# A change to a kernel

A Trainium2 kernel in raw Bass. Each change is traced through the code before it is run; then its result is given, and at the end why.

## The inputs

From the reference program:

~~~python
D_MODEL = 1024
BATCH = 1
SEQ = 256
DEPTH = 2
D_MIX = D_MODEL
POOL_WIDTH = D_MIX // 4
POOL_WINDOWS = (2, 4, 8, 16)
POOL_GROUP = POOL_WIDTH // len(POOL_WINDOWS)
QK_NOPE = 128
QK_ROPE = 64
V_HEAD = 128
ATTN_WIDTH = D_MIX - POOL_WIDTH
N_HEADS = ATTN_WIDTH // V_HEAD
Q_LORA = 384
KV_LORA = 256
IN_WIDTH = POOL_WIDTH + Q_LORA + KV_LORA + QK_ROPE
ROPE_THETA = 10000.0
Q_BLOCK = 128
N_EXPERTS = 64
TOP_K = 8
N_GROUPS = 8
TOPK_GROUPS = 4
D_EXPERT = D_MODEL // 4
ROUTED_SCALE = 2.5
DISPATCH_BLOCK = 256
DEEPNORM_ALPHA = (2.0 * DEPTH) ** 0.25
DEEPNORM_BETA = (8.0 * DEPTH) ** -0.25
LN_EPS = 1e-5
RMS_EPS = 1e-6
kernel_name = "hybrid_pool_mla_moe_deepnorm_adaln"
_drawn_inputs = setup_inputs
def setup_inputs(seed: int = 0) -> dict:
    key = jax.random.key(seed)
    ks = jax.random.split(key, 26)
    L, D, E, F = DEPTH, D_MODEL, N_EXPERTS, D_EXPERT
    def nrm(k, shape, scale):
        return jax.random.normal(k, shape, jnp.float32) * scale
    return {
        "x": nrm(ks[0], (BATCH, SEQ, D), 1.0),
        "c": nrm(ks[1], (BATCH, D), 1.0),
        "positions": (jnp.arange(SEQ, dtype=jnp.int32)[None, :]
                      + jax.random.randint(ks[2], (BATCH, 1), 0, 4096, dtype=jnp.int32)),
        "w_ada": nrm(ks[3], (L, D, 6 * D), D ** -0.5),
        "b_ada": nrm(ks[4], (L, 6 * D), 0.01),
        "w_in": nrm(ks[5], (L, D, IN_WIDTH), D ** -0.5),
        "q_norm_g": 1.0 + nrm(ks[6], (L, Q_LORA), 0.01),
        "kv_norm_g": 1.0 + nrm(ks[7], (L, KV_LORA), 0.01),
        "w_uq": nrm(ks[8], (L, Q_LORA, N_HEADS * (QK_NOPE + QK_ROPE)), Q_LORA ** -0.5),
        "w_ukv": nrm(ks[9], (L, KV_LORA, N_HEADS * (QK_NOPE + V_HEAD)), KV_LORA ** -0.5),
        "w_pool": nrm(ks[10], (L, len(POOL_WINDOWS), POOL_GROUP, POOL_GROUP), POOL_GROUP ** -0.5),
        "pool_scale": 1.0 + nrm(ks[11], (L, POOL_WIDTH), 0.1),
        "w_out": nrm(ks[12], (L, D_MIX, D), DEEPNORM_BETA * D_MIX ** -0.5),
        "ln1_g": 1.0 + nrm(ks[13], (L, D), 0.01),
        "ln1_b": nrm(ks[14], (L, D), 0.01),
        "w_router": nrm(ks[15], (L, D, E), D ** -0.5),
        "router_bias": nrm(ks[16], (L, E), 0.01),
        "w_exp_gate": nrm(ks[17], (L, E, D, F), D ** -0.5),
        "w_exp_up": nrm(ks[18], (L, E, D, F), D ** -0.5),
        "w_exp_down": nrm(ks[19], (L, E, F, D), DEEPNORM_BETA * F ** -0.5),
        "w_sh_gate": nrm(ks[20], (L, D, F), D ** -0.5),
        "w_sh_up": nrm(ks[21], (L, D, F), D ** -0.5),
        "w_sh_down": nrm(ks[22], (L, F, D), DEEPNORM_BETA * F ** -0.5),
        "ln2_g": 1.0 + nrm(ks[23], (L, D), 0.01),
        "ln2_b": nrm(ks[24], (L, D), 0.01),
    }
def setup_inputs(seed=0):
    import zlib
    import numpy as np
    out = dict(_drawn_inputs(seed))
    spreads = {}
    factors = {'q_norm_g': 7.072, 'kv_norm_g': 4.11}
    for name, (base, spread) in spreads.items():
        noise = np.random.default_rng([zlib.crc32(name.encode()), seed]).standard_normal(out[name].shape)
        drawn = base * np.exp(spread * noise) if base else spread * noise
        out[name] = __import__('jax').numpy.asarray(drawn.astype(out[name].dtype))
    for name, factor in factors.items():
        out[name] = (out[name] * factor).astype(out[name].dtype)
    return out
~~~

## The kernel

This version passes the check below. Parts that the changes do not touch are left out, as marked.

~~~python
from contextlib import ExitStack
import numpy as np
import concourse.bass as bass
from concourse import mybir
P = 128
F32 = mybir.dt.float32
F32R = mybir.dt.float32r
I32 = mybir.dt.int32
ALU = mybir.AluOpType
ACT = mybir.ActivationFunctionType
AX_X = mybir.AxisListType.X
NT = 2
T = NT * P
D = 1024
KT = D // P
L = 2
assert L == 2
WINDOWS = (2, 4, 8, 16)
POOL = 256
QL, KVL, ROPE, NOPE, VH = 384, 256, 64, 128, 128
HALF = ROPE // 2
H = 6
INW = POOL + QL + KVL + ROPE
HW = INW // 2
QW = NOPE + ROPE
E, NG, TOPG, TOPK = 64, 8, 4, 8
F = 256
FT = F // P
PAIR_UNIT = P // 2
QUAD_UNIT = P // 4
RING = 4
SLOTS = 6
HEAD = 2
FORCED = (4, 2)
CYCLES = 10
CYCLE = 6
NROUNDS = HEAD + 2 * CYCLES
assert 2 * HEAD + CYCLES * CYCLE == E
PAIR_RANKS = ((0, 2, 16, 4, 14, 6, 8, 10, 18, 12, 20, 22), (0, 18, 16, 4, 10, 6, 8, 14, 2, 12, 20, 22))
QUAD_RANKS = ((44, 56, 60, 40, 32, 52, 48, 24, 28, 36), (28, 56, 60, 40, 32, 52, 48, 44, 24, 36))
ALPHA = (2.0 * L) ** 0.25
LN_EPS, RMS_EPS = 1e-5, 1e-6
ROUTED = 2.5
SCALE = float(QW) ** -0.5
NEG = -1e30
ADA_W = 2048
ADA_BUFS = 4
ADA_JOBS = ((None, 0, 8), (None, 24, 32))
NEXT_JOB = 16
CHUNKS = 4
CHUNK_W = 2 * D // CHUNKS
P0_W = KT * CHUNK_W
WIN_ORDER = (5, 6, 7, 0, 1, 2, 3, 4)
TWO_PI_PARTS = (6.28125, 0.0019350051879882812, 3.0199159819567396e-07)
MAGIC = 12582912.0
SLOT_W = 3 * KT * F
W2_W = 3456
B0 = 1
MAXB = B0 + L * ((HEAD + CYCLES) * (T // PAIR_UNIT) + CYCLES * (T // QUAD_UNIT))
C_ID = 0
C_MASK = C_ID + P
C_UP = C_MASK + 3 * P
C_ONE = C_UP + P
C_IOTA = C_ONE + P
C_FREQ = C_IOTA + PAIR_UNIT
C_LT = C_FREQ + HALF
C_KEY = C_LT + NG * NG
C_KEYC = C_KEY + L * E
C_NUM = C_KEYC + L
C_ORDER = C_NUM + 1
C_WEIGHT = C_ORDER + L * E
C_STEP = C_WEIGHT + E
C_SEL = C_STEP + T // QUAD_UNIT
C_SEL4 = C_SEL + 1
C_N = C_SEL4 + 4
# ... lines 76 to 116 left out
def decoder_trunk(nc, x, c, positions, w_ada, b_ada, w_in, q_norm_g, kv_norm_g, w_uq, w_ukv, w_pool,
                  pool_scale, w_out, ln1_g, ln1_b, w_router, router_bias, w_exp_gate, w_exp_up,
                  w_exp_down, w_sh_gate, w_sh_up, w_sh_down, ln2_g, ln2_b, consts_dram, band_dram, out):
    mod_dram = nc.dram_tensor("mod_rows", (L, 6 * D), F32, kind="Internal").ap()
    ds = bass.ds
    with ExitStack() as ctx:
        ctx.enter_context(nc.allow_non_contiguous_dma(reason="short vectors laid on partitions"))
        def sb(name, cols, dt=F32, rows=P):
            return ctx.enter_context(nc.sbuf_tensor(name, [rows, cols], dt))
        def sem(name):
            return ctx.enter_context(nc.semaphore(name))
# ... lines 128 to 133 left out
        scat = ctx.enter_context(nc.sbuf_tensor("scat", [P, T + 2 * D + NT * P], F32R))
        idg = ctx.enter_context(nc.sbuf_tensor("idg", [P, 8 + P + 8], F32R))
# ... lines 136 to 151 left out
        xT3 = xT.rearrange("p (k t) -> p k t", k=KT)
# ... lines 153 to 159 left out
        router3 = router_sb[:, :].rearrange("p (k e) -> p k e", k=KT)
# ... lines 161 to 170 left out
        def part_w(s, first, n):
            tensor, base = slot_at[s]
            return tensor[:, base + first:base + first + n]
        def gate_w(s):
            return part_w(s, 0, KT * F).rearrange("p (k f) -> p k f", k=KT)
        def up_w(s):
            return part_w(s, KT * F, KT * F).rearrange("p (k f) -> p k f", k=KT)
        def down_w(s):
            return part_w(s, 2 * KT * F, KT * F).rearrange("p (k d) -> p k d", k=FT)
# ... lines 180 to 182 left out
        def p0_chunk(c):
            base = c * P0_W if c < 3 else 2 * SLOT_W + NT * INW
            return ring[:, base:base + P0_W].rearrange("p (k h n) -> p k h n", k=KT, h=2)
# ... lines 186 to 188 left out
        def carve(n):
            at[0] += n
            return ring[:, at[0] - n:at[0]]
# ... lines 192 to 210 left out
        PT = temp[:, 768:1536].rearrange("p (b n) -> p b n", b=2)
        junk = temp[:, 1536:1536 + QL]
        mt = [0]
        def moe(n):
            mt[0] += n
            return w2[:, mt[0] - n:mt[0]]
        hTb = moe(KT * P).rearrange("p (k n) -> p k n", k=KT)
        ST = scat[:, 0:T]
        y_hi, y_lo = scat[:, T:T + D], scat[:, T + D:T + 2 * D]
        S = scat[:, T + 2 * D:].rearrange("p (j n) -> p j n", j=NT)
# ... lines 221 to 223 left out
        mid = moe(F)
        midT = moe(FT * P).rearrange("p (k n) -> p k n", k=FT)
        R = moe(NT * E).rearrange("p (j e) -> p j e", j=NT)
        ghl_at = w2_at + 4 * mt[0]
        moe(2 * NT * E)
        G2 = nc.alloc_sbuf_tensor_at("G2", [P, 2 * NT * E], F32R, offset=ghl_at)[:, :].rearrange("p (s j e) -> p s j e", s=2, j=NT)
        TW = 8 + P
# ... lines 231 to 233 left out
        gslot = moe(1)
        shmid = acc0[:, 3 * 512:4 * 512].rearrange("p (k t) -> p k t", k=FT)
        rbias = moe(E)
        assert mt[0] <= W2_W, mt
        shsil = temp[:, 1536:2048]
        def rt(i, n=NT * E):
            return temp[:, i:i + n]
        score = rt(0).rearrange("p (j e) -> p j e", j=NT)
        choice = rt(128).rearrange("p (j e) -> p j e", j=NT)
        top2 = rt(256)
# ... lines 244 to 247 left out
        G = rt(256).rearrange("p (j e) -> p j e", j=NT)
# ... lines 249 to 275 left out
        mx = small[:, 60:72].rearrange("p (h s) -> p h s", h=H)
        nmx = small[:, 72:84].rearrange("p (h s) -> p h s", h=H)
        sm = small[:, 84:96].rearrange("p (h s) -> p h s", h=H)
        rsm = small[:, 96:108].rearrange("p (h s) -> p h s", h=H)
        ubase = small[0:1, 108:109]
        cs = sb("cs", NT * ROPE)
        cosv = cs[:, 0:NT * HALF].rearrange("p (j r) -> p j r", j=NT)
        sinv = cs[:, NT * HALF:].rearrange("p (j r) -> p j r", j=NT)
        c8 = temp[0:KT, 0:P]
        gb16 = temp[0:2 * KT, P:2 * P]
        ang = temp[:, 512:512 + NT * HALF].rearrange("p (j r) -> p j r", j=NT)
        turns = temp[:, 576:576 + NT * HALF].rearrange("p (j r) -> p j r", j=NT)
        red = temp[:, 640:640 + NT * HALF].rearrange("p (j r) -> p j r", j=NT)
        ps = ctx.enter_context(nc.psum_tensor("ps", [P, 8, 512], F32))
        acc3 = ps[:, 0:4, :].rearrange("p (j h) n -> p j h n", j=NT)
        MOD_BANK = (None, 6, 7)
        LAT_BANK = (4, 5, 7)
        X2_BANK = ((4, 5), (5, 7))
        JOB_BANK = (2, 3, 4, 5, 7)
        B_F, B_T, B_0, B_1 = 4, 5, 6, 7
        P0_COL = 448
        names = """consts_in x_in c_in pos_in eps_set cT_done c32_ready bias_in mod_val_ready acc0_zeroed acc0_bias_in mod1_summed
        p0_done p0_columns modl_ready mod_written n2_ready rope_ready layer_ready xT_done xT_ready proj_done
        projA_ready projD_ready ssq_ready std_ready lat_ready krp_ready band_in tm_done tm_ready lat_done latT_ready
        krT_done krT_ready vec_in wpool_in pool_done pool_ready jobs_done jobsA_ready jobsD_ready uq_in ukv_in qr_ready
        qrT_done qrT_ready scores_done s_ready exp_ready probs_ready pT_done PT_ready pv_done pv_ready wout_in mix_done
        rows1_in rows2_in ln_stats ln_std cols_in t_ready h2A_ready h2D_ready first_link gates_ready table_warm
        back_done order_read bias_zeroed p0_summed otab_ready x1_ready x2_ready sum2_ready nmu2_ready var2_ready
        std2_ready part2_ready h2T_done router_in rbias_in logits_done esc_ready sh_up_done R_ready shsil_ready
        shmid_ready sel_ready sh_gate_done rank_done table_ready sh_landed gate_done S_ready gath_done hT_ready gu_done
        sil_ready mid_ready midT_done midT_ready down_done ST_done ST_ready y0_ready y1_ready scat_done sh_free
        out_done ang_ready hi_ready place_ready order_done rc_ready ident_ready gates_split hi_copied hx_ready G_ready
        gT_done dve_link waits_passed dist_ready""".split()
        s = {n: sem(n) for n in names}
        ada_landed = [sem(f"ada_landed{i}") for i in range(ADA_BUFS)]
        ada_used = [sem(f"ada_used{i}") for i in range(ADA_BUFS)]
        p0_landed = [sem(f"p0_landed{i}") for i in range(CHUNKS * 2)]
        win_landed = [sem(f"win_landed{i}") for i in range(CHUNKS)]
        gu_landed = [[sem(f"gu_landed{half}_{i}") for i in range(SLOTS // 2)] for half in range(2)]
        down_landed = [sem(f"down_landed{i}") for i in range(SLOTS // 2)]
        def passed(eng):
            eng.sem_inc(s["waits_passed"], 1)
        def btab_value(eng, r):
            return eng.value_load(btab[0:1, ds(r, 1)], min_val=B0, max_val=MAXB)
        def blocks(eng, r):
            begin = btab_value(eng, r)
            return begin, btab_value(eng, r + 1)
        def placed(eng, place):
            return eng.value_load(otab[0:1, ds(place, 1)], min_val=0, max_val=E - 1)
        block = ctx.enter_context(nc.Block())
        def start_counts(eng, counts="", twice="", ones=()):
            for n in counts.split():
                eng.sem_inc(s[n], B0)
            for n in twice.split():
                eng.sem_inc(s[n], 2 * B0)
            for one in ones:
                eng.sem_inc(one, 1)
        @block.sync
        def _(sp):
# ... lines 335 to 340 left out
            def ada_tiles(l, part, kts):
                for kt in kts:
                    n = ADA_JOBS[l][part] + kt
                    sp.wait_ge(ada_used[n % ADA_BUFS], n // ADA_BUFS + 1)
                    src = w_ada[ds(l, 1), kt * P:(kt + 1) * P, part * ADA_W:(part + 1) * ADA_W]
                    sp.dma_start(ada[n % ADA_BUFS], src.rearrange("a p (g n) -> p (a g) n", g=4)).then_inc(ada_landed[n % ADA_BUFS], 16)
            def next_tiles(kts):
                for kt in kts:
                    n = NEXT_JOB + kt
                    sp.wait_ge(ada_used[n % ADA_BUFS], n // ADA_BUFS + 1)
                    src = w_ada[1:2, kt * P:(kt + 1) * P, 0:ADA_W]
                    sp.dma_start(ada_at[n % ADA_BUFS], src.rearrange("a p n -> p (a n)")).then_inc(ada_landed[n % ADA_BUFS], 16)
            def ada_bias(l, part):
                sp.wait_ge(s["bias_zeroed"], l + 1)
                src = b_ada[ds(l, 1), part * ADA_W:(part + 1) * ADA_W]
                sp.dma_start(mod_bias[part][0:P:32, :], src.rearrange("a (g n) -> (a g) n", g=4)).then_inc(s["bias_in"], 16)
            def store_mod(l, part):
                sp.wait_ge(s["mod_val_ready"], l * 2 + part)
                dst = mod_dram[ds(l, 1), part * ADA_W:(part + 1) * ADA_W].rearrange("a (g n) -> (a g) n", g=4)
                sp.dma_start(dst, mod_val[part][0:P:32, :]).then_inc(s["mod_written"], 16)
            def lay(w, l):
                return w[ds(l, 1)]
            def load_gate_up(l, half, slots, experts):
                dst, w = ((gate_w, w_exp_gate), (up_w, w_exp_up))[half]
                for slot, e in zip(slots, experts):
                    src = w[ds(l, 1), ds(e, 1)].rearrange("a b (p k) f -> p (a b k) f", k=KT)
                    sp.dma_start(dst(slot), src).then_inc(gu_landed[half][slot // 2], 16)
            def load_down(l, slots, experts):
                for slot, e in zip(slots, experts):
                    sp.dma_start(down_w(slot), w_exp_down[ds(l, 1), ds(e, 1)].rearrange("a b (p k) d -> p (a b k) d", k=FT)).then_inc(down_landed[slot // 2], 16)
            def row(dst, src, sm_):
                sp.dma_start(dst, src.to_broadcast([P, D])).then_inc(sm_, 16)
            def load_w_in(l, first, end, piece):
                src = lay(w_in, l).rearrange("a (k p) n -> p (a k) n", p=P)
                sp.dma_start(win3[:, first:end, :], src[:, first:end, :]).then_inc(win_landed[piece], 16)
            def vectors(l):
                sp.dma_start(colv[:, 0:3], lay(q_norm_g, l).rearrange("a (k p) -> p (a k)", p=P)).then_inc(s["vec_in"], 16)
                sp.dma_start(colv[:, 3:5], lay(kv_norm_g, l).rearrange("a (k p) -> p (a k)", p=P)).then_inc(s["vec_in"], 16)
                sp.dma_start(colv[:, 5:7], lay(pool_scale, l).rearrange("a (k p) -> p (a k)", p=P)).then_inc(s["vec_in"], 16)
            def load_pool(l):
                for g in range(2):
                    sp.dma_start(wpool3[:, g, :], w_pool[ds(l, 1), 2 * g:2 * g + 2].rearrange("a g c d -> (a g c) d")).then_inc(s["wpool_in"], 16)
            def load_uq(l):
                sp.dma_start(uq3, lay(w_uq, l).rearrange("a (k p) n -> p (a k) n", p=P)).then_inc(s["uq_in"], 16)
            def load_ukv(l):
                sp.dma_start(ukv3, lay(w_ukv, l).rearrange("a (k p) n -> p (a k) n", p=P)).then_inc(s["ukv_in"], 16)
# ... lines 387 to 391 left out
            for l in range(L):
                def mod_row(dst, m, sm_):
                    row(dst, mod_dram[ds(l, 1), m * D:(m + 1) * D], sm_)
# ... lines 395 to 433 left out
                def load_w_out(first, end):
                    src = lay(w_out, l).rearrange("a (k p) n -> p (a k) n", p=P)
                    sp.dma_start(wout3[:, first:end, :], src[:, first:end, :]).then_inc(s["wout_in"], 16)
# ... lines 437 to 440 left out
                ada_tiles(l, 2, (0, 1, 2, 3))
                sp.dma_start(router3, lay(w_router, l).rearrange("a (p k) e -> p (a k) e", k=KT)).then_inc(s["router_in"], 16)
                row(lng_row, lay(ln1_g, l), s["rows1_in"])
                row(lnb_row, lay(ln1_b, l), s["rows1_in"])
# ... lines 445 to 466 left out
                sp.wait_ge(s["pv_ready"], (l + 1) * H)
                sp.dma_start(gate_w(3), lay(w_sh_gate, l).rearrange("a (p k) f -> p (a k) f", k=KT)).then_inc(s["sh_landed"], 16)
                sp.dma_start(up_w(3), lay(w_sh_up, l).rearrange("a (p k) f -> p (a k) f", k=KT)).then_inc(s["sh_landed"], 16)
                sp.dma_start(down_w(3), lay(w_sh_down, l).rearrange("a (k p) d -> p (a k) d", p=P)).then_inc(s["sh_landed"], 16)
# ... lines 471 to 549 left out
        def _(pe):
# ... lines 551 to 558 left out
            pe.wait_ge(s["c32_ready"], 1)
            def keep_busy(bank, n, width=512):
                for _ in range(n):
                    mm(ps[:, bank, 0:width], ident, steady[:, 0:width], start=True, stop=True)
            def modulation(l, part, kts):
                for kt in kts:
                    n = ADA_JOBS[l][part] + kt
                    pe.wait_ge(ada_landed[n % ADA_BUFS], (n // ADA_BUFS + 1) * 16)
                    passed(pe)
                    for g in range(4):
                        last = mm(ps[32 * g:32 * g + 32, MOD_BANK[part], :], c32v[:, kt, :], ada[n % ADA_BUFS][:, g, :],
                                  start=kt == 0, stop=kt == KT - 1)
                    last.then_inc(ada_used[n % ADA_BUFS], 1)
            def project_in(kt, j, first, end):
                for half in range(2):
                    last = mm(ps[:, 2 * j + half, 0:HW], xT3[:, kt, j * P:(j + 1) * P],
                              win3[:, kt, half * HW:(half + 1) * HW], start=first, stop=end)
                if end:
                    last.then_inc(s["proj_done"], 1)
            loads = [0] * (SLOTS // 2)
            for l in range(L):
                if l == 0:
                    def turn_x(c):
                        if c >= 2:
                            pe.wait_ge(s["xT_ready"], 2 * (c - 1))
                        for kt in (2 * c, 2 * c + 1):
                            for j in range(NT):
                                last = tr(ps[:, 4 + c % 2, (kt % 2) * T + j * P:(kt % 2) * T + (j + 1) * P],
                                          x3[:, j, kt * P:(kt + 1) * P], ident)
                        last.then_inc(s["xT_done"], 1)
# ... lines 589 to 592 left out
                    def turn_chunk(c):
                        pe.wait_ge(s["p0_done"], c + 1)
                        for i in range(2):
                            for h in range(2):
                                at_col = c * CHUNK_W + h * CHUNK_W // 2 + i * P
                                last = mm(ps[:, 7, h * KT + 2 * c + i:h * KT + 2 * c + i + 1], acc0[:, at_col:at_col + P],
                                          ones[:, 0:1], start=True, stop=True)
                        last.then_inc(s["p0_columns"], 1)
# ... lines 601 to 614 left out
                    def turn_x2(j):
                        pe.wait_ge(s["n2_ready"], j + 1)
                        if j:
                            pe.wait_ge(s["xT_ready"], 2 * KT)
                        tv = t3[:, j, :].rearrange("p (k q) -> p k q", k=KT)
                        for upper_half in (1, 0):
                            for k in range(4):
                                last = tr(ps[:, X2_BANK[j][upper_half], k * P:(k + 1) * P], tv[:, 4 * upper_half + k, :], ident)
                            last.then_inc(s["xT_done"], 1)
# ... lines 624 to 664 left out
                def job_bank(n):
                    if n in (5, 6):
                        pe.wait_ge(s["jobsD_ready"], l * 2 + n - 4)
                    elif n >= 7:
                        pe.wait_ge(s["jobsA_ready"], l * 10 + n - 6)
                    return ps[:, JOB_BANK[n % 5], :]
# ... lines 671 to 721 left out
                def turn_probs(h):
                    pe.wait_ge(s["probs_ready"], l * H + h + 1)
                    for i in range(3):
                        last = tr(ps[:, h, i * P:(i + 1) * P], sP[:, h % 2, i * P:(i + 1) * P], ident)
                    last.then_inc(s["pT_done"], 1)
# ... lines 727 to 747 left out
                def mix(j, half):
                    for kt in range(KT):
                        last = mm(acc3[:, j, half, :], xT3[:, kt, j * P:(j + 1) * P],
                                  wout3[:, kt, half * 512:(half + 1) * 512], start=kt == 0, stop=kt == KT - 1)
                    last.then_inc(s["mix_done"], 1)
                def turn_normed(j):
                    pe.wait_ge(s["t_ready"], l * NT + j + 1)
                    tv = t3[:, j, :].rearrange("p (q k) -> p k q", k=KT)
                    for kt in range(KT):
                        tr(ps[:, 4 + kt // 2, (kt % 2) * T + j * P:(kt % 2) * T + (j + 1) * P],
                           tv[:, kt, :], ident).then_inc(s["h2T_done"], 1)
                mix(0, 0)
                mix(0, 1)
                pe.wait_ge(s["mod_val_ready"], (l + 1) * 2)
                mix(1, 0)
                turn_normed(0)
                mix(1, 1)
                if l == 0:
                    pe.wait_ge(s["p0_done"], CHUNKS + 1)
                    for g in range(4):
                        last = mm(ps[32 * g:32 * g + 32, 0, :], ones[:, 0:32], acc0[:, g * 512:(g + 1) * 512], start=True, stop=True)
                    last.then_inc(s["p0_summed"], 1)
                keep_busy(1, 6 if l == 0 else 4)
                turn_normed(1)
                def shared(w, bank, f, kts=range(KT)):
                    for kt in kts:
                        last = mm(ps[:, bank, f * T:(f + 1) * T], w[:, kt, f * P:(f + 1) * P], xT3[:, kt, :],
                                  start=kt == 0, stop=kt == KT - 1)
                    return last
                pe.wait_ge(s["h2A_ready"], (l + 1) * KT)
                pe.wait_ge(s["router_in"], (l + 1) * 16)
                pe.wait_ge(s["sh_landed"], (l + 1) * 48)
                for kt in range(KT):
                    pe.wait_ge(s["h2D_ready"], l * KT + kt + 1)
                    for j in range(NT):
                        last = mm(ps[:, 1 + j, 0:E], xT3[:, kt, j * P:(j + 1) * P], router3[:, kt, :],
                                  start=kt == 0, stop=kt == KT - 1)
                    if kt == KT - 1:
                        last.then_inc(s["logits_done"], 1)
                    shared(gate_w(3), 3, 0, (kt,))
                shared(gate_w(3), 3, 1).then_inc(s["sh_gate_done"], 1)
                pe.wait_ge(s["esc_ready"], l + 1)
                shared(up_w(3), 2, 0)
                for j in range(NT):
                    for half in range(2):
                        for k in range(4):
                            last = tr(ps[:, 4 + 2 * j + half, k * P:(k + 1) * P],
                                      xT3[:, 4 * half + k, j * P:(j + 1) * P], ident)
                        last.then_inc(s["back_done"], 1)
                pe.wait_ge(s["sel_ready"], l + 1)
                mm(ps[:, 0, 0:E], upper, sel[:, 0, :], start=True, stop=True)
                mm(ps[:, 0, E:2 * E], ones, sel[:, 0, :], start=True, stop=False)
                mm(ps[:, 0, E:2 * E], upper, sel[:, 1, :], start=False, stop=True)
                for j in range(NT):
                    mm(ps[0:E, 0, 2 * E:3 * E], ones[:, 0:E], sel[:, j, :], start=j == 0, stop=j == 1)
                for j in range(NT):
                    last = mm(ps[0:E, 0, 3 * E:3 * E + 1], sel[:, j, :], ones[:, 0:1], start=j == 0, stop=j == 1)
                last.then_inc(s["rank_done"], 1)
                if l == 0:
                    for i in range(4):
                        last = mm(ps[:, 1, P0_COL + i:P0_COL + 2 * KT:4], acc0[:, i * P:(i + 1) * P], one_of_4, start=True, stop=True)
                    last.then_inc(s["p0_columns"], 1)
                shared(up_w(3), 2, 1, range(4))
                pe.wait_ge(s["place_ready"], l + 1)
                passed(pe)
                mm(ps[0:1, 0, 4 * E:5 * E], ecol[0:E, 2:3], place[0:E, :], start=True, stop=True)
                mm(ps[0:1, 0, 5 * E:6 * E], const[0:E, C_NUM:C_NUM + 1], place[0:E, :], start=True, stop=True).then_inc(s["order_done"], 1)
                shared(up_w(3), 2, 1, range(4, KT)).then_inc(s["sh_up_done"], 1)
                def gather(half):
                    q = slice(half * 512, (half + 1) * 512)
                    for j in range(NT):
                        for part in (hx_hi, hx_lo):
                            last = mm(ps[:, B_0 + half, :], S[:, j, :], part[:, j, q],
                                      start=j == 0 and part is hx_hi, stop=j == NT - 1 and part is hx_lo)
                    last.then_inc(s["gath_done"], 1)
                def turn_gathered(b, half):
                    pe.wait_ge(s["G_ready"], (b + l) * 2 + half + 1)
                    passed(pe)
                    for k in range(4):
                        c = 4 * half + k
                        last = tr(ps[:, B_1 - half, k * P:(k + 1) * P], G_sb[:, c * P:(c + 1) * P], ident)
                    last.then_inc(s["gT_done"], 1)
                def turned(b):
                    for j in range(NT):
                        last = mm(ps[:, B_T, j * TW:(j + 1) * TW], S[:, j, :], turn_by[j], start=True, stop=True)
                    last.then_inc(s["ST_done"], 1)
                b0 = B0 if l == 0 else total
                pe.wait_ge(s["S_ready"], b0 + 2 * l + 1)
                pe.wait_ge(s["hx_ready"], (l + 1) * 4)
# ... lines 837 to 841 left out
                for j in reversed(range(NT)):
                    if j == 0:
# ... lines 844 to 852 left out
                        passed(pe)
                    for f in range(FT):
                        for half in range(2):
                            last = mm(acc3[:, j, half, :], shmid[:, f, j * P:(j + 1) * P],
                                      down_w(3)[:, f, half * 512:(half + 1) * 512], start=f == 0, stop=f == FT - 1)
                last.then_inc(s["sh_free"], 1)
                pe.wait_ge(s["table_ready"], l + 2)
                passed(pe)
                end = btab_value(pe, 0)
                for rd in range(NROUNDS):
                    if rd < HEAD:
                        pairs = (rd,)
                    else:
                        pairs = (2, 0) if (rd - HEAD) % 2 == 0 else (1,)
                    slots = [2 * q + g for q in pairs for g in range(2)]
                    for q in pairs:
# ... lines 869 to 874 left out
                    with pe.Fori(begin, end) as b:
# ... lines 876 to 878 left out
                        def project(weights, bank):
                            for kt in range(KT):
                                for g, k in enumerate(slots):
                                    last = mm(ps[unit * g:unit * g + unit, bank, 0:F], hTb[:, kt, unit * g:unit * g + unit],
                                              weights(k)[:, kt, :], start=kt == 0, stop=kt == KT - 1)
                            return last
                        project(gate_w, B_F).then_inc(s["gate_done"], 1)
                        for q in pairs:
                            pe.wait_ge(gu_landed[1][q], loads[q] * 32)
# ... lines 888 to 898 left out
                        def down(half, bank):
                            for f in range(FT):
                                for g, k in enumerate(slots):
                                    last = mm(ps[unit * g:unit * g + unit, bank, :], midT[:, f, unit * g:unit * g + unit],
                                              down_w(k)[:, f, half * 512:(half + 1) * 512], start=f == 0, stop=f == FT - 1)
                            last.then_inc(s["down_done"], 1)
# ... lines 905 to 929 left out
        def _(act):
            fn = nc.scalar.activation
            tables = [0]
            def table_for(function):
                act.wait_ge(s["table_warm"], tables[0])
                fn(warm, eps_ln, function).then_inc(s["table_warm"], 1)
                tables[0] += 1
            start_counts(act, "sil_ready", "hT_ready G_ready")
            act.wait_ge(s["eps_set"], 1)
            act.wait_ge(s["cT_done"], 1)
            fn(c32v, ps[:, 4, 0:KT].unsqueeze(2).to_broadcast([P, KT, 32]), ACT.Silu).then_inc(s["c32_ready"], 1)
            act.wait_ge(s["ang_ready"], 1)
            fn(sinv, ang, ACT.Sin)
            fn(cosv, red, ACT.Sin).then_inc(s["rope_ready"], 1)
            for l in range(L):
                if l == 0:
                    table_for(ACT.Sqrt)
                    for kt in range(KT):
                        act.wait_ge(s["xT_done"], kt // 2 + 1)
                        act.wait_ge(s["modl_ready"], kt // 2 + 1)
                        fn(xT3[:, kt, :], ps[:, 4 + kt // 2 % 2, (kt % 2) * T:(kt % 2 + 1) * T], ACT.Identity,
                           scale=modl[:, KT + kt:KT + kt + 1], bias=modl[:, kt:kt + 1]).then_inc(s["xT_ready"], 1)
                else:
                    table_for(ACT.Sqrt)
                    for j in range(NT):
# ... lines 955 to 957 left out
                        for i, kt in enumerate(WIN_ORDER):
                            if i in (0, 3):
                                act.wait_ge(s["xT_done"], CHUNKS + 2 * j + (1 if i == 0 else 2))
                            fn(xT3[:, kt, j * P:(j + 1) * P], ps[:, X2_BANK[j][kt // 4], (kt % 4) * P:(kt % 4 + 1) * P], ACT.Identity,
                               scale=modl[:, KT + kt:KT + kt + 1], bias=modl[:, kt:kt + 1]).then_inc(s["xT_ready"], 1)
                act.wait_ge(s["proj_done"], l * NT + 1)
                fn(proj3[:, 0, :].rearrange("p (b n) -> p b n", b=2), ps[:, 0:2, 0:HW], ACT.Copy).then_inc(s["projA_ready"], 1)
                if l:
                    act.wait_ge(s["x2_ready"], NT)
                for j in range(NT):
                    act.wait_ge(s[("projA_ready", "projD_ready")[j]], l + 1)
                    n = l * 4 + 2 * j
                    fn(junk, proj3[:, j, POOL:POOL + QL], ACT.Square, scale=float(QL) ** -0.5,
                       accum_out=ssq[:, j, 0:1]).then_inc(s["ssq_ready"], 1)
                    act.wait_ge(s["ssq_ready"], n + 1)
                    fn(junk[:, 0:KVL], proj3[:, j, POOL + QL:POOL + QL + KVL], ACT.Square, scale=float(KVL) ** -0.5,
                       accum_out=ssq[:, j, 1:2]).then_inc(s["ssq_ready"], 1)
                    act.wait_ge(s["ssq_ready"], n + 2)
                    fn(rms[:, j, :], ssq[:, j, :], ACT.Sqrt, bias=eps_rms).then_inc(s["std_ready"], 1)
                table_for(ACT.Exp)
                act.wait_ge(s["vec_in"], (l + 1) * 48)
                for k in range(5):
                    act.wait_ge(s["lat_done"], l * 3 + k // 2 + 1)
                    fn(latT3[:, k, :], ps[:, LAT_BANK[k // 2], (k % 2) * T:(k % 2 + 1) * T], ACT.Copy,
                       scale=colv[:, k:k + 1]).then_inc(s["latT_ready"], 1)
                act.wait_ge(s["krT_done"], l + 1)
                fn(krT3, ps[:, 0, :].rearrange("p (v t) -> p v t", v=2), ACT.Copy).then_inc(s["krT_ready"], 1)
                for n in range(2, 12):
# ... lines 986 to 989 left out
                    elif n < 8:
                        dst, src = kT3[:, 2 * (n - 5):2 * (n - 5) + 2, :], b.rearrange("p (h t) -> p h t", h=2)
                    else:
                        j, hh = divmod(n - 8, 2)
                        dst, src = v3[:, j, hh * 3 * VH:(hh + 1) * 3 * VH], b[:, 0:3 * VH]
# ... lines 995 to 997 left out
                def exps(h):
                    act.wait_ge(s["s_ready"], l * H + h + 1)
                    fn(sP[:, h % 2, 0:P], sP[:, h % 2, 0:P], ACT.Exp, scale=SCALE, bias=nmx[:, h, 0:1], accum_out=sm[:, h, 0:1])
                    fn(sP[:, h % 2, P:3 * P], sP[:, h % 2, P:3 * P], ACT.Exp, scale=SCALE, bias=nmx[:, h, 1:2],
                       accum_out=sm[:, h, 1:2]).then_inc(s["exp_ready"], 1)
                def mixed(h):
                    act.wait_ge(s["pv_done"], l * H + h + 1)
                    fn(xT3[:, 2 + h, :], ps[:, h, 0:T], ACT.Copy).then_inc(s["pv_ready"], 1)
                exps(0)
                for h in range(H):
                    if h + 1 < H:
                        exps(h + 1)
                    act.wait_ge(s["pT_done"], l * H + h + 1)
                    if h >= 2:
                        act.wait_ge(s["pv_done"], l * H + h - 1)
                    fn(PT[:, h % 2, :], ps[:, h, 0:3 * P], ACT.Copy).then_inc(s["PT_ready"], 1)
                    if h >= 1:
                        mixed(h - 1)
                mixed(H - 1)
                def norm(j):
                    table_for(ACT.Sqrt)
                    act.wait_ge(s["ln_stats"], l * 2 * NT + j + 1)
                    fn(std[:, j:j + 1], mv[:, j, 1:2], ACT.Sqrt, bias=eps_ln).then_inc(s["ln_std"], 1)
                norm(0)
                act.wait_ge(s["mix_done"], l * 4 + 2)
                for kt in range(KT):
                    act.wait_ge(s["h2T_done"], l * NT * KT + (kt | 1) + 1)
                    fn(xT3[:, kt, 0:P], ps[:, 4 + kt // 2, (kt % 2) * T:(kt % 2) * T + P], ACT.Identity,
                       scale=gain_col[:, kt:kt + 1], bias=offset_col[:, kt:kt + 1]).then_inc(s["h2A_ready"], 1)
                norm(1)
                table_for(ACT.Exp)
                act.wait_ge(s["x1_ready"], l + 1)
                act.wait_ge(s["logits_done"], l + 1)
                fn(score, ps[:, 1:3, 0:E], ACT.Exp, scale=-1.0).then_inc(s["esc_ready"], 1)
                table_for(ACT.Silu)
                act.wait_ge(s["sh_gate_done"], l + 1)
                fn(shsil, ps[:, 3, :], ACT.Silu).then_inc(s["shsil_ready"], 1)
                for n in range(4):
                    j, half = divmod(n, 2)
                    act.wait_ge(s["back_done"], l * 4 + n + 1)
                    fn(hx_hi[:, j, half * 512:(half + 1) * 512], ps[:, 4 + n, :], ACT.Copy).then_inc(s["hi_copied"], 1)
                def gathered(b, half):
                    act.wait_ge(s["gath_done"], (b + l) * 2 + half + 1)
                    passed(act)
                    fn(G_sb[:, half * 512:(half + 1) * 512], ps[:, B_0 + half, :], ACT.Copy).then_inc(s["G_ready"], 1)
                def gathered_T(b, half):
                    act.wait_ge(s["gT_done"], (b + l) * 2 + half + 1)
                    passed(act)
                    fn(hTb[:, 4 * half:4 * half + 4, :], ps[:, B_1 - half, :].rearrange("p (k n) -> p k n", k=4), ACT.Copy).then_inc(s["hT_ready"], 1)
                b0 = B0 if l == 0 else total
                for half in range(2):
                    gathered(b0, half)
                for half in range(2):
                    gathered_T(b0, half)
                act.wait_ge(s["table_ready"], l + 2)
                passed(act)
                with act.Fori(0, NROUNDS) as r:
                    begin, end = blocks(act, r)
                    with act.Fori(begin, end) as b:
                        act.wait_ge(s["gate_done"], b + 1)
                        act.wait_ge(s["mid_ready"], b)
                        fn(sil, ps[:, B_F, 0:F], ACT.Silu).then_inc(s["sil_ready"], 1)
                        for half in range(2):
                            gathered(b + 1, half)
# ... lines 1062 to 1067 left out
                for j in range(NT):
                    n = j + 1
                    act.wait_ge(s["sum2_ready"], n)
                    passed(act)
                    fn(G_sb, t3[:, j, :], ACT.Identity, scale=-1.0 / D, accum_out=nmu[:, j:j + 1]).then_inc(s["nmu2_ready"], 1)
                    act.wait_ge(s["nmu2_ready"], n)
                    fn(G_sb, t3[:, j, :], ACT.Square, bias=nmu[:, j:j + 1], accum_out=ssd[:, j:j + 1]).then_inc(s["var2_ready"], 1)
                    act.wait_ge(s["var2_ready"], n)
                    fn(std[:, j:j + 1], ssd[:, j:j + 1], ACT.Sqrt, scale=1.0 / D, bias=eps_ln).then_inc(s["std2_ready"], 1)
        @block.gpsimd
        def _(pool):
# ... lines 1079 to 1085 left out
            for l in range(L):
                def one_hot(count, n):
                    shape = [P, NT, n, P // n]
                    iota = const[:, C_IOTA:C_IOTA + P // n].unsqueeze(1).unsqueeze(1).to_broadcast(shape)
                    eng.tensor_tensor(S.rearrange("p j (g n) -> p j g n", g=n), iota,
                                      Rc[:, :, 0:n].unsqueeze(3).to_broadcast(shape), ALU.subtract).then_inc(s["dist_ready"], 1)
                    pool.wait_ge(s["dist_ready"], count)
                    passed(pool)
                    return eng.tensor_scalar(S, S, 0.0, None, ALU.is_equal)
                if l:
                    pool.wait_ge(s["layer_ready"], l)
# ... lines 1097 to 1099 left out
                if l == 0:
                    pool.wait_ge(s["mod1_summed"], 1)
                    eng.memset(acc0[:, :], 0.0).then_inc(s["acc0_zeroed"], 1)
                first = B0 if l == 0 else last
                pool.wait_ge(s["R_ready"], l + 1)
                passed(pool)
# ... lines 1106 to 1148 left out
        def _(dve):
# ... lines 1150 to 1152 left out
            def plink(ins):
                links[1] += 1
                ins.then_inc(s["dve_link"], 1)
                dve.wait_ge(s["dve_link"], links[1])
# ... lines 1157 to 1164 left out
            def reduce_angle(dst, quarter):
                plink(v.tensor_scalar(turns, ang, 0.15915494309189535, 0.25 * quarter, ALU.mult, ALU.add))
                plink(v.tensor_scalar(turns, turns, MAGIC, None, ALU.add))
                plink(v.tensor_scalar(turns, turns, -MAGIC, None, ALU.add))
                src = ang
                for part in TWO_PI_PARTS:
                    plink(v.scalar_tensor_tensor(dst, turns, -part, src, ALU.mult, ALU.add))
                    src = dst
                if quarter:
                    plink(v.tensor_scalar(dst, dst, 1.5707963267948966, None, ALU.add))
                return v.tensor_scalar(dst, dst, 3.1415925, -3.1415925, ALU.min, ALU.max)
# ... lines 1176 to 1179 left out
            for l in range(L):
                def link(ins, own=False):
                    links[1] += 1
                    ins.then_inc(s["dve_link"], 1)
                    dve.wait_ge(s["dve_link"], links[1])
                    if own:
                        passed(dve)
                def mod_value(part, plus_one):
                    n = ADA_JOBS[l][part] + KT - 1
                    if part == 1:
                        dve.wait_ge(s["mod1_summed"], l + 1)
                    else:
                        dve.wait_ge(ada_used[n % ADA_BUFS], n // ADA_BUFS + 2)
                    dve.wait_ge(s["bias_in"], (l + 1) * 32)
                    first = v.tensor_tensor(mod_val[part], ps[:, MOD_BANK[part], :], mod_bias[part], ALU.add)
                    if plus_one is None:
                        return first
                    link(first)
                    return v.tensor_scalar(mod_val[part][plus_one, :], mod_val[part][plus_one, :], 1.0, None, ALU.add)
                def gate_part(kts):
                    for kt in kts:
                        n = ADA_JOBS[l][1] + kt
                        buf, tile = n % ADA_BUFS, ada_at[n % ADA_BUFS]
                        dve.wait_ge(ada_landed[buf], (n // ADA_BUFS + 1) * 16)
                        passed(dve)
                        if kt == 0:
                            ins = v.tensor_scalar(acc0[:, :], tile, c32v[:, kt, 0:1], None, ALU.mult)
                        else:
                            ins = v.scalar_tensor_tensor(acc0[:, :], tile, c32v[:, kt, 0:1], acc0[:, :], ALU.mult, ALU.add)
                        ins.then_inc(ada_used[buf], 1)
                        dve.wait_ge(ada_used[buf], n // ADA_BUFS + 2)
                def next_part(kts):
                    for kt in kts:
                        n = NEXT_JOB + kt
                        buf = n % ADA_BUFS
                        dve.wait_ge(ada_landed[buf], (n // ADA_BUFS + 1) * 16)
                        ins = v.scalar_tensor_tensor(acc0[:, :], ada_at[buf], c32v[:, kt, 0:1], acc0[:, :], ALU.mult, ALU.add)
                        ins.then_inc(ada_used[buf], 1)
                        dve.wait_ge(ada_used[buf], n // ADA_BUFS + 2)
                def project_out():
                    dve.wait_ge(s["proj_done"], (l + 1) * NT)
                    v.tensor_copy(proj3[:, 1, :].rearrange("p (b n) -> p b n", b=2), ps[:, 2:4, 0:HW]).then_inc(s["projD_ready"], 1)
                def latents(j):
                    dve.wait_ge(s["std_ready"], l * NT + j + 1)
                    link(v.reciprocal(ssq[:, j, :], rms[:, j, :]))
                    for a, n, k in ((POOL, QL, 0), (POOL + QL, KVL, 1)):
                        ins = v.tensor_scalar(proj3[:, j, a:a + n], proj3[:, j, a:a + n], ssq[:, j, k:k + 1], None, ALU.mult)
                    ins.then_inc(s["lat_ready"], 1)
# ... lines 1228 to 1287 left out
                def scores(h):
                    dve.wait_ge(s["scores_done"], l * H + h + 1)
                    if h >= 2:
                        dve.wait_ge(s["pT_done"], l * H + h - 1)
                    link(v.tensor_tensor(sP[:, h % 2, :], ps[:, h, 0:3 * P], mask, ALU.add))
                    v.reduce_max(mx[:, h, 0:1], sP[:, h % 2, 0:P], AX_X)
                    link(v.reduce_max(mx[:, h, 1:2], sP[:, h % 2, P:3 * P], AX_X))
                    v.tensor_scalar(nmx[:, h, :], mx[:, h, :], -SCALE, None, ALU.mult).then_inc(s["s_ready"], 1)
# ... lines 1296 to 1303 left out
                def norm_stats(j, done):
                    for half in range(2):
                        q = slice(half * 512, (half + 1) * 512)
                        if done is not None:
                            dve.wait_ge(done, (l * NT + j) * 2 + half + 1)
                        link(v.tensor_tensor(t3[:, j, q], acc3[:, j, half, :], g_row[:, q], ALU.mult))
                        link(v.scalar_tensor_tensor(t3[:, j, q], x3[:, j, q], ALPHA, t3[:, j, q], ALU.mult, ALU.add))
                        ins = v.bn_stats(bn[:, j, 6 * half:6 * half + 6], t3[:, j, q])
                    link(ins, own=True)
                    v.bn_aggr(mv[:, j, :], bn[:, j, :]).then_inc(s["ln_stats"], 1)
                def normalise(j, count):
                    dve.wait_ge(s["ln_std"], count)
                    link(v.reciprocal(rstd[:, j:j + 1], std[:, j:j + 1]))
                    return v.tensor_scalar(t3[:, j, :], t3[:, j, :], mv[:, j, 0:1], rstd[:, j:j + 1], ALU.subtract, ALU.mult)
                def norm_x(j):
                    link(v.tensor_tensor(x3[:, j, :], t3[:, j, :], lng_row, ALU.mult))
                    return v.tensor_tensor(x3[:, j, :], x3[:, j, :], lnb_row, ALU.add)
# ... lines 1321 to 1345 left out
                if l == 0:
                    dve.wait_ge(s["p0_summed"], 1)
                    v.tensor_copy(acc0[:, 0:512], ps[:, 0, :])
                dve.wait_ge(s["esc_ready"], l + 1)
                dve.wait_ge(s["rbias_in"], (l + 1) * 16)
                link(v.tensor_scalar(score, score, 1.0, None, ALU.add))
# ... lines 1352 to 1394 left out
                for n in range(4):
# ... lines 1396 to 1403 left out
                    v.tensor_tensor(hx_lo[:, j, q], ps[:, 4 + n, :], hx_hi[:, j, q].bitcast(F32), ALU.subtract).then_inc(s["hx_ready"], 1)
                dve.wait_ge(s["shsil_ready"], l + 1)
                dve.wait_ge(s["sh_up_done"], l + 1)
                v.tensor_tensor(shmid.rearrange("p k t -> p (k t)"), shsil, ps[:, 2, :], ALU.mult).then_inc(s["shmid_ready"], 1)
                if l == 0:
                    dve.wait_ge(s["p0_columns"], CHUNKS + 1)
# ... lines 1410 to 1439 left out
                def turned(b):
                    dve.wait_ge(s["ST_done"], b + l + 1)
                    passed(dve)
                    for g in range(4):
                        q = slice(g * QUAD_UNIT, (g + 1) * QUAD_UNIT)
                        parts_of_gate = ps[q, B_T, P:P + 16].rearrange("p (s g) -> p g s", g=4)
                        v.tensor_reduce(gslot[q, :], parts_of_gate[:, g, :], AX_X, ALU.add)
                    return v.tensor_copy(ST.rearrange("p (j n) -> p j n", j=NT),
                                         ps[:, B_T, 0:2 * (P + 16)].rearrange("p (j n) -> p j n", j=NT)[:, :, 0:P])
                def parts(b, half, bank):
                    hi, lo = (y[:, half * 512:(half + 1) * 512] for y in (y_hi, y_lo))
                    dve.wait_ge(s["down_done"], b * 2 + half + 1)
                    v.tensor_copy(hi, ps[:, bank, :]).then_inc(s["hi_ready"], 1)
                    dve.wait_ge(s["hi_ready"], b * 2 + half + 1)
                    return v.tensor_tensor(lo, ps[:, bank, :], hi.bitcast(F32), ALU.subtract)
                with dve.Fori(0, NROUNDS) as r:
                    begin, end = blocks(dve, r)
                    with dve.Fori(begin, end) as b:
# ... lines 1458 to 1466 left out
                        dve.wait_ge(s["down_done"], b * 2)
                        v.tensor_copy(midT.rearrange("p k n -> p (k n)"), ps[:, B_T, 0:FT * P]).then_inc(s["midT_ready"], 1)
                        parts(b, 0, B_0).then_inc(s["y0_ready"], 1)
                        parts(b, 1, B_F).then_inc(s["y1_ready"], 1)
# ... lines 1471 to 1499 left out
_INS = ["x", "c", "positions", "w_ada", "b_ada", "w_in", "q_norm_g", "kv_norm_g", "w_uq", "w_ukv", "w_pool",
        "pool_scale", "w_out", "ln1_g", "ln1_b", "w_router", "router_bias", "w_exp_gate", "w_exp_up",
        "w_exp_down", "w_sh_gate", "w_sh_up", "w_sh_down", "ln2_g", "ln2_b"]
def kernel(**inputs):
# ... lines 1504 to 1508 left out
    for name in _INS + ["consts", "band"]:
        a = np.ascontiguousarray({"consts": consts, "band": band}[name] if name in ("consts", "band") else inputs[name])
        arrays[f"in_{name}"] = a
        args.append(nc.dram_tensor(f"in_{name}", a.shape, mybir.dt.from_np(a.dtype), kind="ExternalInput").ap())
    out = nc.dram_tensor("out_x", (1, T, D), F32, kind="ExternalOutput").ap()
# ... lines 1514 to 1517 left out
~~~

## The check

Each version is built for the chip and then run in the instruction-level simulator with its race detector on. The run must end, and the outputs must be finite and agree with the reference within bounds. A version can fail by a data race, a semaphore race, a deadlock, NaN or inf, wrong values, a read of memory that it has not written, or a refusal by the build. The simulator fills memory that was never written with NaN and refuses most reads of bytes that still belong to an earlier tile. The race detector takes semaphore waits and drains, with what follows from them, as order. Queue order serves between TensorE's matmuls and transposes, except in the row-tile case below; on another engine it does not order a compute instruction's write after an earlier compute instruction's read, whatever the distance. It also counts as data races, when nothing orders them, two engines on one PSUM bank and 32-partition quadrant, reads included; two matmuls from different row tiles of one tiling mode into one bank and quadrant; and two Pool instructions in which different Q7 cores both read or both write the same 16 partitions, the cores being counted from each operand's start partition. A wait on an engine's compute instruction covers its earlier compute instructions. Most reads of SBUF or PSUM bytes last written under another tensor's name are refused, padding included.

## Change 1, to the kernel above

~~~diff
--- before.py
+++ after.py
@@ -294,6 +294,7 @@
         JOB_BANK = (2, 3, 4, 5, 7)
         B_F, B_T, B_0, B_1 = 4, 5, 6, 7
         P0_COL = 448
+        GATE_BANK, GATE_COL = (1, 3), (NT * E, 0)
         names = """consts_in x_in c_in pos_in eps_set cT_done c32_ready bias_in mod_val_ready acc0_zeroed acc0_bias_in mod1_summed
         p0_done p0_columns modl_ready mod_written n2_ready rope_ready layer_ready xT_done xT_ready proj_done
         projA_ready projD_ready ssq_ready std_ready lat_ready krp_ready band_in tm_done tm_ready lat_done latT_ready
@@ -767,26 +768,36 @@
                     for g in range(4):
                         last = mm(ps[32 * g:32 * g + 32, 0, :], ones[:, 0:32], acc0[:, g * 512:(g + 1) * 512], start=True, stop=True)
                     last.then_inc(s["p0_summed"], 1)
-                keep_busy(1, 6 if l == 0 else 4)
-                turn_normed(1)
                 def shared(w, bank, f, kts=range(KT)):
                     for kt in kts:
                         last = mm(ps[:, bank, f * T:(f + 1) * T], w[:, kt, f * P:(f + 1) * P], xT3[:, kt, :],
                                   start=kt == 0, stop=kt == KT - 1)
                     return last
+                def logits(j, kt):
+                    return mm(ps[:, 1, j * E:(j + 1) * E], xT3[:, kt, j * P:(j + 1) * P], router3[:, kt, :],
+                              start=kt == 0, stop=kt == KT - 1)
+                def shared_gate(j, f, kt):
+                    at_col = GATE_COL[j] + f * P
+                    return mm(ps[:, GATE_BANK[j], at_col:at_col + P], gate_w(3)[:, kt, f * P:(f + 1) * P],
+                              xT3[:, kt, j * P:(j + 1) * P], start=kt == 0, stop=kt == KT - 1)
                 pe.wait_ge(s["h2A_ready"], (l + 1) * KT)
                 pe.wait_ge(s["router_in"], (l + 1) * 16)
+                for kt in range(KT):
+                    logits(0, kt)
                 pe.wait_ge(s["sh_landed"], (l + 1) * 48)
+                for f in range(FT):
+                    for kt in range(KT):
+                        shared_gate(0, f, kt)
+                turn_normed(1)
                 for kt in range(KT):
                     pe.wait_ge(s["h2D_ready"], l * KT + kt + 1)
-                    for j in range(NT):
-                        last = mm(ps[:, 1 + j, 0:E], xT3[:, kt, j * P:(j + 1) * P], router3[:, kt, :],
-                                  start=kt == 0, stop=kt == KT - 1)
+                    last = logits(1, kt)
                     if kt == KT - 1:
                         last.then_inc(s["logits_done"], 1)
-                    shared(gate_w(3), 3, 0, (kt,))
-                shared(gate_w(3), 3, 1).then_inc(s["sh_gate_done"], 1)
-                pe.wait_ge(s["esc_ready"], l + 1)
+                    shared_gate(1, 0, kt)
+                for kt in range(KT):
+                    last = shared_gate(1, 1, kt)
+                last.then_inc(s["sh_gate_done"], 1)
                 shared(up_w(3), 2, 0)
                 for j in range(NT):
                     for half in range(2):
@@ -1028,10 +1039,13 @@
                 table_for(ACT.Exp)
                 act.wait_ge(s["x1_ready"], l + 1)
                 act.wait_ge(s["logits_done"], l + 1)
-                fn(score, ps[:, 1:3, 0:E], ACT.Exp, scale=-1.0).then_inc(s["esc_ready"], 1)
+                fn(score, ps[:, 1, 0:NT * E].rearrange("p (j e) -> p j e", j=NT), ACT.Exp, scale=-1.0).then_inc(s["esc_ready"], 1)
                 table_for(ACT.Silu)
                 act.wait_ge(s["sh_gate_done"], l + 1)
-                fn(shsil, ps[:, 3, :], ACT.Silu).then_inc(s["shsil_ready"], 1)
+                for j in range(NT):
+                    last = fn(shsil.rearrange("p (f t) -> p f t", f=FT)[:, :, j * P:(j + 1) * P],
+                              ps[:, GATE_BANK[j], GATE_COL[j]:GATE_COL[j] + FT * P].rearrange("p (f n) -> p f n", f=FT), ACT.Silu)
+                last.then_inc(s["shsil_ready"], 1)
                 for n in range(4):
                     j, half = divmod(n, 2)
                     act.wait_ge(s["back_done"], l * 4 + n + 1)
~~~

### Trace

1. The diff by hunk.
- Constants: `GATE_BANK = (1, 3)`, `GATE_COL = (128, 0)`.
- PE: `keep_busy(1, ...)` is removed. `logits(j, kt)` writes bank 1, columns j*64 to j*64+64. `shared_gate(0, f, kt)` writes bank 1, columns 128+128f onward. `shared_gate(1, f, kt)` writes bank 3, columns 128f onward. The tile-0 work moves ahead of `turn_normed(1)`. `pe.wait_ge(s["esc_ready"], l + 1)` is removed.
- ACT: `score` reads bank 1 columns 0:128. One Silu becomes two, reading bank 1 columns 128:384 and bank 3 columns 0:256; `shsil_ready` rides on the second.

2. Shapes and layout. Logits: `xT3` slice [128,128] stationary, `router3[:, kt, :]` 64 wide, output [128,64]. Gate: weights [128,128], moving [128,128], output [128,128] fp32 inside one bank. Bank 1 holds logits at 0:64 and 64:128 and gates at 128:256 and 256:384. `shsil` viewed as (f=2, t=256) gets f*256 + j*128 + n, which is the old layout `f * T + t`. The source view (f n) with n=128 matches. All operands are legal for PE and ACT.

3. Do the groups sharing a bank clear each other's bits? The Trainium skill, "PSUM — Partial Sum Buffer", states that a first matmul clears the written-bits of the whole bank on the quadrants it writes but leaves the data, and that two groups open together in one bank and quadrant, each with such a first matmul, break each other. Bank 1 runs logits(0) kt 0..7, gate(0,f=0), gate(0,f=1), then logits(1), each closed before the next opens. In the `h2D_ready` loop, logits(1) in bank 1 interleaves with gate(1,0) in bank 3, which are different banks. gate(1,1) opens after gate(1,0) has closed. The finished sums keep their data, so values survive.

4. Deadlock? PE now waits `h2A_ready >= (l+1)*8` before `turn_normed(1)`. ACT's copies wait `h2T_done >= l*16 + (kt|1) + 1`, that is 2,2,4,4,6,6,8,8 for l=0 and 18..24 for l=1. `turn_normed(0)` alone supplies those eight increments. `mix_done >= l*4+2` comes from mix(0,1). `sh_landed` follows `pv_ready`, which is earlier. `t_ready` for tile 1 needs ACT's `norm(1)`, which follows the h2A copies and needs no later PE work in the printed lines. No cycle appears.

5. Early writes into bank 1. This bank is `acc3[:, 0, 1]`, read by DVE in `norm_stats(0)`. The normalised tile 0 depends on those statistics, and `turn_normed(0)` waits `t_ready >= l*2+1`, a DVE count that covers the earlier DVE reads. Logits(0) comes after that wait, so the write is ordered. `xT3[:, kt, 0:P]` is read after `h2A_ready`, and the tile-1 columns after `h2D_ready >= l*8+kt+1`. gate(1,1) follows the last of those waits. Banks 2 and 3 (`acc3[:, 1]`) are written only after `t_ready >= l*2+2`. `turn_normed(1)` into banks 4 to 7 now follows all of ACT's h2A reads, which is stricter than before.

6. ACT's Exp reads bank 1 after `logits_done`, carried by logits(1, 7). A wait on it covers the earlier PE instructions, including all tile-0 gate matmuls. The next PE writes are gate(1,0,7) and gate(1,1) in bank 3, then `shared(up_w(3), 2, 0)` in bank 2. The removed `esc_ready` wait kept that bank 2 write off the Exp read of banks 1:3. The Exp no longer touches bank 2, so that guard has nothing left to protect there.

7. What else did the `esc_ready` wait cover? It followed ACT's `x1_ready` wait, so it carried DVE progress to PE. The back transposes write banks 4 to 7, which the h2D producers read. PE waits `h2D_ready` up to (l+1)*8 and `h2A_ready` up to (l+1)*8 before them, and these cover both readers. Bank 0 is read by `v.tensor_copy(acc0[:, 0:512], ps[:, 0, :])` and rewritten after `sel_ready`, a later DVE count, unchanged.

8. The new read: ACT Silu on bank 1 columns 128:384. It starts after `sh_gate_done >= l+1`. Who touches bank 1 next? For l == 0 PE runs
`mm(ps[:, 1, P0_COL + i:P0_COL + 2 * KT:4], ...)`, columns 448:464, all four quadrants.
Between `sh_gate_done` and this matmul the only PE wait is `pe.wait_ge(s["sel_ready"], l + 1)`. Does `sel_ready` follow the Silu? In the printed DVE code the routing starts at `dve.wait_ge(s["esc_ready"], l + 1)`, which covers ACT up to the Exp only. DVE's `shsil_ready` wait stands after the `hx_lo` loop, which depends on `back_done` and `hi_copied`, and it lies after the routing lines. ACT runs Exp, `table_for(ACT.Silu)`, then the Silu, so `esc_ready` precedes the Silu and says nothing about it.

9. Before the change the only bank 1 reader was the Exp, ordered by `esc_ready`, and the Silu read bank 3 alone. Now ACT's read of 128:384 and PE's write of 448:464 share bank 1 with no printed chain in either direction. The matmuls increment `p0_columns`, which ACT does not wait on. The same PSUM page warns that disjoint columns of one bank and quadrant still collide, and the check counts two engines on one bank and quadrant as a data race. Lines 1352 to 1394, where `sel_ready` is incremented, are left out. An ACT wait there that covers the Silu is not shown, and no printed PE wait before these matmuls names `shsil_ready` or `hi_copied`.

10. Remaining places. DVE reads those columns after `p0_columns >= CHUNKS + 1`, printed below `dve.wait_ge(s["shsil_ready"], l + 1)`, so DVE and ACT are ordered on bank 1. The down matmuls into `acc3` read `shmid`, which is produced after `shsil_ready`; their waits are in left-out lines 837 to 852. The two Silus write disjoint columns of `shsil`, and the increment on the second covers the first. Semaphore counts per layer are unchanged: one each for `logits_done`, `sh_gate_done`, `shsil_ready`. No SBUF is added. For l=1 the P0 matmuls are absent.

11. Weighing. Build, values, liveness and counts close in steps 2 to 7 and 10. The one open fault is the bank 1 conflict of steps 8 and 9 in layer 0, between ACT's tile-0 Silu and PE's `P0_COL` matmuls. The lack of order does not depend on timing, so the detector should report it on any schedule unless the unseen routing lines hold a later ACT wait. The forecast is a data race on PSUM bank 1.

Verdict before the run: it fails with a data race (chance of passing: 12 in 100).

### Result

The version failed with a data race.

~~~text
PsumBankConflict: PSUM bank conflict (core 0): PE WRITE(ps) and the earlier Activation READ(ps) both use PSUM bank 1, partitions 0-31, and nothing orders them: the earlier instruction is Activation instruction #77 and engine PE is only synchronized with Activation instructions through #75.
Prior Instruction I-8555 : ACT Activation wait:S[sh_gate_done]>=1 out=[dt.float32@flex_set+5632:[[6144, 128], [256, 2], [1, 128]]] in=[dt.float32@ps_set+640:[[4096, 128], [1, 256]], 0, 1, 0] func=ActivationFunctionType.Silu 
Current Instruction I-1546 :  PE Matmult out=[dt.float32@ps_set+960:[[4096, 128], [4, 4]]] in=[dt.float32@const_set+1260:[[1264, 128], [1, 4]], dt.float32@acc0_set:[[2048, 128], [1, 128]]] start_tensor_calc=True stop_tensor_calc=True tile_size=(128, 128) tile_position=(0, 0) 
~~~

## Trying a fix

Step 9 found it: `ps_set+640` is the Silu on bank 1 from column 128, `ps_set+960` the `P0_COL` matmul at column 448. PE knows Activation through #75; the read is #77. The repair owes PE a `shsil_ready` wait before that matmul.

~~~diff
--- before.py
+++ after.py
@@ -816,4 +816,5 @@
                 last.then_inc(s["rank_done"], 1)
                 if l == 0:
+                    pe.wait_ge(s["shsil_ready"], l + 1)
                     for i in range(4):
                         last = mm(ps[:, 1, P0_COL + i:P0_COL + 2 * KT:4], acc0[:, i * P:(i + 1) * P], one_of_4, start=True, stop=True)
~~~

The count 1 of `shsil_ready` rides on the second Silu, so it covers both Silus before PE writes bank 1 again. They need only `sh_gate_done`, sent earlier by PE, and the Exp that `sel_ready` already follows, so no cycle appears. Its next increment comes later on ACT, after the counted one. The remaining risk is a second conflict in bank 1 or 3 at the shared down matmuls, whose waits are left out; it looks small. Chance of passing: 88 in 100.

The patched version passed the check.

The run confirms that waiting for `shsil_ready` orders both Silus before the layer 0 `P0_COL` matmuls, and the feared conflict at the down matmuls did not appear; the patched version was not run on a chip. It cures the fault and keeps the whole change. PE gives up overlapping those matmuls, and what follows them, with the Silus. The forecast's claim that `sel_ready` follows the Exp rests on left-out lines 1352 to 1394.

## Why change 1 failed

The deciding rule is the check's, named in the message: two engines on one bank and quadrant need an order, whatever the columns. Before the change the Silu read bank 3 only, and `esc_ready` covered the Exp's bank 1 read.

The Trainium skill, "PSUM — Partial Sum Buffer", agrees: accesses that overlap in time raise a collision error and corrupt reads. A chip is exposed; whether the two overlap there was not run.

The trace in hindsight. Steps 8 and 9 decided it, naming the reported pair. The failing run settles step 9's doubt: the left-out routing lines do not cover the Silu. The pass of the patched version shows no second fault behind it.

False words:
- Step 5, "written only after `t_ready >= l*2+2`": `mix(1, 0)` and `mix(1, 1)` write banks 2 and 3 before that wait; it holds for the later gate and up matmuls.
- Step 5, "which is stricter than before": `turn_normed(1)` already followed ACT's h2A reads, since by step 4 `t_ready` for tile 1 needs ACT's `norm(1)`, which stands after those copies, and the kernel before the change passed the check on banks 4 to 7.
- Step 9, "the only bank 1 reader was the Exp": DVE also reads bank 1, in `norm_stats(0)` and `scores(1)`; it holds between `logits_done` and the `P0_COL` matmuls.

Resting on left-out lines: step 5 (`t_ready` as a DVE count), step 7 (what the h2D producers read), step 10 (DVE's read after `p0_columns`).

To carry over. When a change moves a matmul result into spare columns of another PSUM bank, list every access to that bank and its quadrants by an engine other than the new reader's, reads included and also those under `if l == 0`, and check that waits, direct or through other engines, order each before or after the new read itself, not only after an earlier instruction of the reader's engine.
